# A change to a kernel

A Trainium2 kernel in raw Bass. Each change is traced through the code before it is run; then its result is given, and at the end why.

## The inputs

From the reference program:

~~~python
D_MODEL = 1024
BATCH = 1
SEQ = 256
DEPTH = 2
GRID_W = 64
CTX_LEN = 256
N_MIXERS = 2
EPS = 1e-6
MLA_HEADS = 16
Q_LORA = 512
KV_LORA = 256
QK_NOPE = 64
QK_ROPE = 32
V_HEAD = 64
ROPE_THETA = 10000.0
Q_BLOCK = 128
SSD_EXPAND = 2
SSD_INNER = SSD_EXPAND * D_MODEL
SSD_HEADDIM = 64
SSD_HEADS = SSD_INNER // SSD_HEADDIM
SSD_GROUPS = 4
SSD_STATE = 128
SSD_CONV = 5
SSD_CONV_DIM = SSD_INNER + 2 * SSD_GROUPS * SSD_STATE
SSD_IN_DIM = SSD_INNER + SSD_CONV_DIM + 2 * SSD_HEADS
CHUNK = 128
FFN_HIDDEN = ((8 * D_MODEL // 3 + 255) // 256) * 256
kernel_name = "hybrid_mla_ssd_diffusion_block"
_drawn_inputs = setup_inputs
def setup_inputs(seed: int = 0) -> dict:
    key = jax.random.key(seed)
    ks = jax.random.split(key, 32)
    NA = (DEPTH + 1) // 2
    NB = DEPTH // 2
    f32 = jnp.float32
    nrm = lambda k, shape, s: jax.random.normal(k, shape, f32) * s
    gain = lambda k, shape: 1.0 + 0.02 * jax.random.normal(k, shape, f32)
    dt0 = jnp.exp(jax.random.uniform(ks[22], (NB, 2, SSD_HEADS), f32, math.log(1e-3), math.log(1e-1)))
    return {
        "x": nrm(ks[0], (BATCH, SEQ, D_MODEL), 1.0),
        "c": nrm(ks[1], (BATCH, D_MODEL), 1.0),
        "ctx": nrm(ks[2], (BATCH, CTX_LEN, D_MODEL), 1.0),
        "c_ctx": nrm(ks[3], (D_MODEL,), 1.0),
        "ada_w": nrm(ks[4], (DEPTH, D_MODEL, 6 * D_MODEL), D_MODEL ** -0.5),
        "ada_b": nrm(ks[5], (DEPTH, 6 * D_MODEL), 0.02),
        "norm_mix": gain(ks[6], (DEPTH, D_MODEL)),
        "norm_ffn": gain(ks[7], (DEPTH, D_MODEL)),
        "ffn_w1": nrm(ks[8], (DEPTH, D_MODEL, FFN_HIDDEN), D_MODEL ** -0.5),
        "ffn_w3": nrm(ks[9], (DEPTH, D_MODEL, FFN_HIDDEN), D_MODEL ** -0.5),
        "ffn_w2": nrm(ks[10], (DEPTH, FFN_HIDDEN, D_MODEL), FFN_HIDDEN ** -0.5),
        "mla_w_in": nrm(ks[11], (NA, D_MODEL, Q_LORA + KV_LORA + QK_ROPE), D_MODEL ** -0.5),
        "mla_q_norm": gain(ks[12], (NA, Q_LORA)),
        "mla_w_uq": nrm(ks[13], (NA, Q_LORA, MLA_HEADS * (QK_NOPE + QK_ROPE)), Q_LORA ** -0.5),
        "mla_kv_norm": gain(ks[14], (NA, KV_LORA)),
        "mla_w_ukv": nrm(ks[15], (NA, KV_LORA, MLA_HEADS * (QK_NOPE + V_HEAD)), KV_LORA ** -0.5),
        "mla_w_o": nrm(ks[16], (NA, MLA_HEADS * V_HEAD, D_MODEL), (MLA_HEADS * V_HEAD) ** -0.5),
        "ssd_w_in": nrm(ks[17], (NB, D_MODEL, SSD_IN_DIM), D_MODEL ** -0.5),
        "ssd_conv_w": nrm(ks[18], (NB, SSD_CONV, SSD_CONV_DIM), SSD_CONV ** -0.5),
        "ssd_conv_b": nrm(ks[19], (NB, SSD_CONV_DIM), 0.02),
        "ssd_dt_bias": dt0 + jnp.log(-jnp.expm1(-dt0)),
        "ssd_a_log": jnp.log(jax.random.uniform(ks[20], (NB, 2, SSD_HEADS), f32, 1.0, 16.0)),
        "ssd_d": gain(ks[21], (NB, SSD_HEADS)),
        "ssd_norm": gain(ks[23], (NB, SSD_INNER)),
        "ssd_w_o": nrm(ks[24], (NB, SSD_INNER, D_MODEL), SSD_INNER ** -0.5),
        "final_norm": gain(ks[25], (D_MODEL,)),
    }
def setup_inputs(seed=0):
    import zlib
    import numpy as np
    out = dict(_drawn_inputs(seed))
    spreads = {}
    factors = {'norm_mix': 4.543,
     'norm_ffn': 2.882,
     'mla_q_norm': 8.0,
     'mla_kv_norm': 8.0,
     'ssd_conv_b': 25.156,
     'ssd_d': 64.0,
     'ssd_norm': 36.174,
     'final_norm': 8.308}
    for name, (base, spread) in spreads.items():
        noise = np.random.default_rng([zlib.crc32(name.encode()), seed]).standard_normal(out[name].shape)
        drawn = base * np.exp(spread * noise) if base else spread * noise
        out[name] = __import__('jax').numpy.asarray(drawn.astype(out[name].dtype))
    for name, factor in factors.items():
        out[name] = (out[name] * factor).astype(out[name].dtype)
    return out
~~~

## The kernel

This version passes the check below. Parts that the changes do not touch are left out, as marked.

~~~python
import numpy as np
D = 1024
CTX = 256
LAT = 256
TOK = CTX + LAT
KD = D // 128
HEADS = 16
ROPE = 32
QKD = 96
KQ = 512 // 128
KKV = 256 // 128
HID = 2816
KH = HID // 128
# ... lines 14 to 17 left out
INNER = 2048
KI = INNER // 128
EPS = 1e-6
GRID_W = 64
PAR = {}
# ... lines 23 to 40 left out
SO = ZS + 16
F1 = SO + 2 * KD
# ... lines 43 to 50 left out
RING = 4
# ... lines 52 to 68 left out
NORM_K = [8, 2, 4, 8, 8, 0, 8, 8]
SPLIT = {3: (5, 6, 7), 4: (7,)}
NB = [sum(k for v, k in enumerate(NORM_K[:w]) if v not in SPLIT and v != 2) for w in range(len(NORM_K) + 1)]
DONE = [len([v for v in range(w) if v not in SPLIT]) for w in range(len(NORM_K) + 1)]
# ... lines 73 to 82 left out
ADD1, ADD2, ADD3, ADD4 = 11, 20, 28, 36
# ... lines 84 to 90 left out
def program(nc, a, out):
# ... lines 92 to 96 left out
    MUL, ADD, SUB = ALU.mult, ALU.add, ALU.subtract
    ds = bass.ds
    with ExitStack() as fixed:
        def sb(name, shape, dt=f32, stack=fixed):
            return stack.enter_context(nc.sbuf_tensor(name, shape, dt))
        def sem(name):
            return fixed.enter_context(nc.semaphore(name))
        X = sb("residual", [128, KD, TOK])
        raw = [sb(f"raw{i}", [128, 1024]) for i in range(RING)]
        wh = [sb(f"w_hi{i}", [128, 1024], f32r) for i in range(RING)]
        wl = [sb(f"w_lo{i}", [128, 1024], f32r) for i in range(RING)]
        T = sb("scratch", [128, 8, 512])
# ... lines 109 to 115 left out
        mod = [sb(f"mod{i}", [128, 48, 2]) for i in range(2)]
        gain = [sb(f"gain{i}", [128, 8, 2]) for i in range(4)]
        crow = sb("silu_c_rows", [128, 2, 1024])
        eps_q = sb("eps_q", [128, 1])
        bank = [fixed.enter_context(nc.psum_tensor(f"bank{i}", [128, 512], f32)) for i in range(8)]
# ... lines 121 to 124 left out
        with ExitStack() as ph:
            Hmh, Hml = (sb(f"mla_h_{p}", [128, KD, TOK], f32r, ph) for p in ("hi", "lo"))
# ... lines 127 to 131 left out
            cnh, cnl = (sb(f"c_normed_{p}", [128, KQ + KKV, TOK], f32r, ph) for p in ("hi", "lo"))
# ... lines 133 to 136 left out
            q_root, q_scale, q_neg = (sb(f"q_{p}", [128, 4], f32, ph) for p in ("root", "scale", "neg"))
            probs = sb("probs", [128, 3, 512], f32, ph)
            P2, rtmp = (T[:, 5:8, :], probs), T[:, 4, 0:LAT]
            PT = sb("probs_t", [128, 6, 256], f32, ph)
            mx, nm, ssum, rs_ = (sb(f"softmax_{p}", [128, 4], f32, ph) for p in ("max", "negmax", "sum", "inv"))
            def halves(O, j, u, r):
                return O[64 * u:64 * u + 64, ds(j, 1), :].rearrange("p o (s h t) -> p (o s) h t", s=2, h=2)[:, :, r, :]
        with ExitStack() as ph:
            H0h, H0l = (sb(f"ffn0_h_{p}", [128, KD, TOK], f32r, ph) for p in ("hi", "lo"))
            U0h, U0l = (sb(f"ffn0_hidden_{p}", [128, KH, TOK], f32r, ph) for p in ("hi", "lo"))
            vec_w = [T[:, 4 + 2 * r:6 + 2 * r, :].rearrange("p a n -> p (a n)") for r in range(2)]
            vec_prod = sb("matvec_products", [128, 1024], f32, ph)
        with ExitStack() as ph:
            et = misc
            cbf, cbb = X[:, :, 0:128], X[:, :, 128:256]
            with ExitStack() as ph2:
                H1h, H1l = (sb(f"ssd_h_{p}", [128, KD, TOK], f32r, ph2) for p in ("hi", "lo"))
# ... lines 154 to 157 left out
            with ExitStack() as ph2:
                hf = sb("h_space", [128, 2 * KD, TOK], f32, ph2)
                xs2 = sb("xs", [128, 3, GW], f32, ph2)
                hst = sb("state", [128, 2, 2, GW], f32, ph2)
            with ExitStack() as ph2:
                Hyh, Hyl = (sb(f"y_{p}", [128, KI, LAT], f32r, ph2) for p in ("hi", "lo"))
            sb("ssd_space", [128, 12304], f32, ph)
            with ExitStack() as ph2:
                ysplit = sb("y_split", [128, 4, INNER], f32r, ph2)
            xtok = sb("x_tok", [128, 4, INNER], f32, ph)
            Bt = sb("B_tok", [128, 4, GROUPS, 128], f32, ph)
            CT = sb("C_T", [128, GROUPS, LAT], f32, ph)
            zs = sb("z_gate", [128, KI, LAT], f32, ph)
            dt = sb("dt", [128, 4, 64], f32, ph)
            dtA = sb("dtA", [128, 4, 64], f32, ph)
            w6 = sb("state_w", [128, 6, SH], f32, ph)
            E = sb("decay", [128, GH, 128], f32, ph)
            Y = sb("y_tok", [128, 4, GW], f32, ph)
            def squared(g):
                return crow[:, 0 if g == 0 else 1, :]
            def hyh(k):
                at = GW * (k // 4) + LAT * (k % 2)
                return ysplit[:, k % 4 // 2, at:at + LAT]
            def hyl(k):
                at = GW * (k // 4) + LAT * (k % 2)
                return ysplit[:, 2 + k % 4 // 2, at:at + LAT]
            xsf = (T[:, 0, :], T[:, 1, :], tab[:, TAB["cos"]:NTAB], xs2[:, 0, :], xs2[:, 1, :], xs2[:, 2, :])
            def mask_at(d_):
                return hf[:, 0:KD, 128 * d_:128 * d_ + 128]
# ... lines 187 to 195 stand in the diff
        ones_set, silu_c = sem("ones_set"), sem("silu_c_done")
        ada_first = [sem(f"ada_first{i}") for i in range(ADA0 // 2)]
        ada_used = sem("ada_used")
        crow_in, crow_silu, vec_used, vec_out, vec_bias = (sem(x) for x in ("crow_in", "crow_silu", "vec_used", "vec_out", "vec_bias"))
        vec_in = [sem(f"vec_in{i}") for i in range(2)]
        row_cp, row_tr, mod_ev, mod_done = sem("row_copied"), sem("row_turned"), sem("mod_out"), sem("mod_done")
        sq_ready, sq_used, root, inv = sem("sq_ready"), sem("sq_used"), sem("rms_root"), sem("rms_inv")
        x_sq, gate_sq, gate_acc, sum_done = (sem(x) for x in ("x_squared", "gate_squared", "gate_summed", "sum_done"))
        nx, nodd = sem("over_rms"), sem("normed_odd")
        nv, nhi, nlo = sem("normed"), sem("normed_hi"), sem("normed_lo")
        proj_out = sem("proj_out")
        kr_part, kr_done = sem("kr_part"), sem("kr_done")
        q_nope, q_raw, q_ctx, q_perm, rope_part, q_rope = (sem(x) for x in ("q_nope", "q_raw", "q_ctx", "q_swapped", "rope_part", "q_roped"))
        cq_lo, kr_cp, q_rcp = sem("cq_lo"), sem("kr_copied"), sem("q_rcp")
        k_mm, k_out, v_out, v_mm = sem("k_mm"), sem("k_out"), sem("v_out"), sem("v_mm")
        dt_cp, dt_tr = sem("dt_copied"), sem("dt_turned")
        s_mm, maxed, nmax, exp_done, rcp, p_norm = (sem(x) for x in ("scores_mm", "maxed", "negmax", "exp_done", "sum_inv", "p_norm"))
        pt_mm, pt_out, o_mm, o_hi, o_lo = (sem(x) for x in ("pt_mm", "pt_out", "o_mm", "o_hi_", "o_lo_"))
        added, half_out = sem("added"), sem("half_out")
        h_sq, h_sum, h_root, h_inv, h_nv, h_nx, h_odd, h_hi, h_lo = (sem(x) for x in (
            "half_squared", "half_summed", "half_root", "half_inv", "half_normed", "half_over_rms", "half_odd", "half_hi", "half_lo"))
        silu_done, hid_f, hid_hi, hid_lo = (sem(x) for x in ("silu_done", "hid_f", "hid_hi", "hid_lo"))
        up_zero, conv_up, conv_init, conv_tap, conv_y, conv_tr, conv_ev, bt_cp = (sem(x) for x in (
            "up_zero", "conv_up", "conv_init", "conv_tap", "conv_y", "conv_tr", "conv_ev", "bt_copied"))
        dt_dve, dt_act, cum_mm, cum_exp = (sem(x) for x in ("dt_dve", "dt_act", "cum_mm", "cum_exp"))
        w6_done = sem("state_w_done")
        cb_mm, cb_done = sem("cb_mm"), sem("cb_done")
        xs_f, st_mm = sem("xs_f"), sem("states_mm")
        st_cp, st_dec, st_sum, off_mm = (sem(x) for x in ("st_copied", "st_dec", "st_sum", "off_mm"))
        mk_f, mk_b, dec_mm, dec_exp, gb, gd, wf = (sem(x) for x in (
# ... lines 226 to 231 stand in the diff
        out_done, stored = sem("out_done"), sem("stored")
        block = fixed.enter_context(nc.Block())
        @block.sync
        def _(sp):
            def load(n, s, dst_cols, src):
                if late(n, RING):
                    sp.wait_ge(w_lo, n - RING + 1)
                sp.dma_start(raw[s % RING][:, 0:dst_cols], src).then_inc(raw_loaded[s % RING], 16)
            def one(name, t):
                return a[name][ds(t, 1), :, :].rearrange("o p n -> (o p) n")
# ... lines 242 to 251 left out
            sp.dma_start(X[:, :, :], a["xT"]).then_inc(x_in, 16)
# ... lines 253 to 337 left out
            sp.wait_ge(stored, 16 * KD)
        @block.gpsimd
        def _(pool):
# ... lines 341 to 344 left out
            def accumulate(w, n):
                b = SQ[w]
                pool.wait_ge(sum_done, DONE[w])
                for k in range(1, pooled(w)):
# ... lines 349 to 352 left out
                    nc.gpsimd.tensor_tensor(T[:, ACC[w], 0:n], before, T[:, (b + k) % 2, 0:n], ADD).then_inc(sq_used, 2 if k == 1 else 1)
            def over_rms(w, src, c0, c1):
                pool.wait_ge(inv, DONE[w] + 1)
                for k in range(1, NORM_K[w], 2):
                    if k >= 5:
                        pool.wait_ge(nlo, NB[w] + k - 3)
                    nc.gpsimd.tensor_tensor(T[:, 6 + k // 2 % 2, 0:c1 - c0], src(k), T[:, 5, 0:c1 - c0], MUL).then_inc(nx, 1)
            def over_rms_half(w):
                for h, (_, c0, c1) in enumerate(HALF):
                    b = 2 * (w - 3) + h
                    pool.wait_ge(h_inv, b + 1)
                    for k in range(1, KD, 2):
                        if k >= 5:
                            pool.wait_ge(h_lo, 8 * b + k - 3)
                        nc.gpsimd.tensor_tensor(T[:, 6 + k // 2 % 2, c0:c1], X[:, k, c0:c1], T[:, 5, c0:c1], MUL).then_inc(h_nx, 1)
# ... lines 368 to 382 left out
            pool.wait_ge(hid_lo, KH)
            accumulate(4, TOK)
            over_rms_half(4)
            pool.wait_ge(added, ADD2)
            pool.wait_ge(w_used, BC)
# ... lines 388 to 424 left out
            def add_skip(m):
# ... lines 426 to 429 left out
                nc.gpsimd.tensor_tensor(y, y, T[:, 7, :], ADD).then_inc(yx, 1)
            pool.wait_ge(w_used, ZS)
# ... lines 432 to 444 left out
            for m in range(8):
                skip_x(m)
                if m < 5:
                    weigh_x(m + 3)
                add_skip(m)
                if m < 5:
                    backward(m + 3)
                    mask_forward(m + 3)
                if m in (5, 7):
                    pool.wait_ge(gate_sq, 2 if m == 5 else 3)
                    if m == 7:
# ... lines 456 to 462 stand in the diff
            A = nc.scalar.activation
            def hi(n, s):
                if isinstance(n, int) and n >= NBLK:
                    return
                act.wait_ge(raw_loaded[s % RING], 4 * (n - s % RING) + 16)
                if late(n, RING):
                    act.wait_ge(w_used, n - RING + 1)
                c = COLS[s]
                A(wh[s % RING][:, 0:c], raw[s % RING][:, 0:c], ACT.Copy).then_inc(w_hi, 1)
            def square(w, k, src):
# ... lines 473 to 475 left out
                else:
                    act.wait_ge(sum_done, DONE[w])
                A(T[:, m % 2, 0:src.shape[-1]], src, ACT.Square).then_inc(sq_ready, 1)
            def squares(w, m, q0, c0):
                act.wait_ge(added, q0 + m + 1)
                square(w, m, X[:, m, c0:TOK])
            def rms(w, n, dim):
                act.wait_ge(sum_done, DONE[w] + 1)
                if w >= 1:
                    act.wait_ge(inv, DONE[w])
                A(T[:, 4, 0:n], bank[NORM_BANK[w]][:, 0:n], ACT.Sqrt, bias=eps[:, 0:1], scale=1.0 / dim).then_inc(root, 1)
            def sqrt_table(i):
                A(spare[:, i:i + 1], eps[:, 0:1], ACT.Sqrt)
            def square_half(w, i, m, h, count):
                act.wait_ge(added, count)
                _, c0, c1 = HALF[h]
                A(T[:, SQ_AT[w, m], c0:c1], X[:, m, c0:c1], ACT.Square).then_inc(h_sq, 1)
            def rms_half(w, h):
                _, c0, c1 = HALF[h]
                act.wait_ge(h_sum, 2 * (w - 3) + h + 1)
                A(T[:, 4, c0:c1], bank[6 + h][:, 0:256], ACT.Sqrt, bias=eps[:, 0:1], scale=1.0 / D).then_inc(h_root, 1)
            def his_half(w, h, ks, hdst, gn, shift):
                m, c0, c1 = HALF[h]
                b = 2 * (w - 3) + h
                for k in ks:
                    if k % 2 == 0:
                        act.wait_ge(h_nv, 4 * b + k // 2 + 1)
                        A(hdst[:, k, c0:c1], T[:, 2 + k // 2 % 2, c0:c1], ACT.Identity, bias=shift(k, m)).then_inc(h_hi, 1)
                    else:
                        act.wait_ge(h_nx, 4 * b + k // 2 + 1)
                        v = T[:, 6 + k // 2 % 2, c0:c1]
                        A(v, v, ACT.Identity, bias=shift(k, m), scale=gn(k, m)).then_inc(h_odd, 1)
                        act.wait_ge(h_odd, 4 * b + k // 2 + 1)
                        A(hdst[:, k, c0:c1], v, ACT.Copy).then_inc(h_hi, 1)
# ... lines 510 to 527 left out
            def his(w, groups, hdst, shift, ks=None):
                t0 = groups[0][1]
                for k in ks or range(NORM_K[w]):
                    act.wait_ge(nv, NB[w] + k + 1)
# ... lines 532 to 538 left out
            def his_shared(w, groups, hdst, gn, shift):
                t0, t1 = groups[0][1], groups[-1][2]
                for k in range(NORM_K[w]):
                    if k % 2 == 0:
                        act.wait_ge(nv, NB[w] + k + 2)
                        for m, c0, c1 in groups:
                            v = T[:, 2 + k // 2 % 2, c0 - t0:c1 - t0]
                            if shift is None:
                                ins = A(hdst(k, c0, c1), v, ACT.Copy)
                            else:
                                ins = A(hdst(k, c0, c1), v, ACT.Identity, bias=shift(k, m))
                    else:
                        act.wait_ge(nx, ODD[w] + k // 2 + 1)
                        for m, c0, c1 in groups:
                            v = T[:, 6 + k // 2 % 2, c0 - t0:c1 - t0]
                            if shift is None:
                                ins = A(v, v, ACT.Copy, scale=gn(k, m))
                            else:
                                ins = A(v, v, ACT.Identity, bias=shift(k, m), scale=gn(k, m))
                        ins.then_inc(nodd, 1)
                        act.wait_ge(nodd, ODD[w] + k // 2 + 1)
                        ins = A(hdst(k, t0, t1), T[:, 6 + k // 2 % 2, 0:t1 - t0], ACT.Copy)
                    ins.then_inc(nhi, 1)
            act.wait_ge(par_in, 16)
            act.wait_ge(ones_set, 1)
            A(scm[:, :, 0:2].rearrange("p k s -> p s k"), par[:, 0:16].rearrange("p (s k) -> p s k", s=2), ACT.Silu).then_inc(silu_c, 1)
# ... lines 565 to 567 left out
            for k in range(KD):
                A(T[:, k, :], X[:, k, :], ACT.Square).then_inc(x_sq, 1)
# ... lines 570 to 577 left out
            A(crow[:, :, :], crow[:, :, :], ACT.Silu).then_inc(crow_silu, 1)
            whole = [(0, 0, TOK)]
            for t in range(7):
                act.wait_ge(w_used, IN + t + 1)
                if t == 2:
                    A(kf[64:96, 0, :], bank[0][64:96, :], ACT.Copy).then_inc(proj_out, 1)
                elif t < 2:
                    square(1, t, bank[t % 2][:, :])
                    A(cq[:, t, :], bank[t % 2][:, :], ACT.Copy).then_inc(proj_out, 1)
                else:
                    k = t - 3
                    square(2, k, bank[t % 2][:, :])
                    A(cnh[:, KKV + k, :], bank[t % 2][:, :], ACT.Copy, scale=par[:, PAR["q_norm"] + k:PAR["q_norm"] + k + 1]).then_inc(proj_out, 1)
# ... lines 591 to 595 left out
                if t == 5:
                    for b in range(1, 4):
                        A(kf[64:96, b, :], kf[64:96, 0, :], ACT.Copy).then_inc(kr_cp, 1)
            for g in range(8):
                if g < 7:
                    act.wait_ge(v_mm, g + 1)
                else:
                    act.wait_ge(w_used, VB + 2)
                A(v[:, g // 2, 512 * (g % 2):512 * (g % 2) + 512], bank[2 + g % 4][:, :], ACT.Copy).then_inc(v_out, 1)
# ... lines 605 to 645 left out
            def exps(i, p):
# ... lines 647 to 656 left out
                else:
                    for t in range(2):
                        act.wait_ge(nmax, 4 * i + t + 3)
                        A(P[:, 2, 256 * t:256 * t + 256], bank[4][:, 256 * t:256 * t + 256], ACT.Exp,
                          bias=nm[:, 2 + t:3 + t], scale=q_scale[:, t:t + 1], accum_out=ssum[:, 2 + t:3 + t]).then_inc(exp_done, 1)
# ... lines 662 to 703 left out
            def hidden(j, g, u, nt, U, n, s):
                act.wait_ge(w_used, n + 1)
                if late(g, 2):
                    act.wait_ge(hid_f, g - 1)
                A(T[:, u, 0:nt], bank[2 + 2 * u][:, 0:nt], ACT.Silu).then_inc(silu_done, 1)
                hi(n + 4, s + 4)
                hi(n + 5, s + 5)
                act.wait_ge(hid_f, g + 1)
                A(U[:, ds(j, 1), :].rearrange("p o t -> p (o t)"), T[:, 2 + u, 0:nt], ACT.Copy).then_inc(hid_hi, 1)
# ... lines 713 to 725 left out
            def conv(t, n, s, u, kind):
                seg = slice(1, 2) if kind == "C" else slice(0, 2)
                o = bank[2 + t if kind == "B" and t >= 2 else u]
                act.wait_ge(w_used, n + 1)
                if late(t, 2):
                    act.wait_ge(conv_tap, 4 * t - 4)
                if kind == "C":
                    A(up[:, u, 1, 2:258], o[:, 256:512], ACT.Copy).then_inc(conv_up, 1)
                else:
                    A(up[:, u, :, 2:258], o[:, :].rearrange("p (s t) -> p s t", s=2), ACT.Copy).then_inc(conv_up, 1)
                act.wait_ge(conv_up, t + 1)
                acc = T[:, u, :].rearrange("p (s t) -> p s t", s=2)[:, seg, :]
                A(acc, up[:, u, seg, 0:256], ACT.Identity, bias=par[:, ds(PAR["conv_b"] + t, 1)],
                  scale=par[:, ds(PAR["conv_w"] + 5 * t, 1)]).then_inc(conv_init, 1)
# ... lines 740 to 745 left out
                if kind == "C":
                    A(CT[:, t - 4:t - 3, :], acc, ACT.Silu).then_inc(conv_y, 1)
                    return
                y = T[:, 2 + u, :].rearrange("p (s t) -> p s t", s=2)[:, seg, :]
                A(y, acc, ACT.Silu).then_inc(conv_y, 1)
                if kind == "B":
                    act.wait_ge(conv_y, t + 1)
                    A(BT[:, t, :], T[:, 2 + u, 256:512], ACT.Copy).then_inc(bt_cp, 1)
            for t in range(8):
                conv(t, BC + t, BC + t, t % 2, "BC"[t // 4])
            act.wait_ge(w_used, DT + 1)
            A(dtT[:, :], bank[4][0:64, :], ACT.Copy).then_inc(dt_cp, 1)
# ... lines 758 to 761 left out
            A(V_[:, 2, :], V_[:, 1, :], ACT.Exp, scale=-1.0).then_inc(dt_act, 1)
# ... lines 763 to 773 left out
            def z_out(t):
                act.wait_ge(w_used, ZS + t + 1)
                A(zs[:, t, :], bank[z_bank(t)][:, 0:LAT], ACT.Copy).then_inc(z_cp, 1)
                hi(ZS + t + 4, ZS + t + 4)
            def z_silu(g):
                act.wait_ge(z_cp, 4 * g + 4)
                z = zs[:, 4 * g:4 * g + 4, :]
                A(z, z, ACT.Silu).then_inc(z_done, 1)
# ... lines 782 to 789 left out
            def start_state(e):
# ... lines 791 to 793 left out
                A(hst[:, e % 2, 0, :], bank[0][:, :], ACT.Copy).then_inc(st_cp, 1)
# ... lines 795 to 805 left out
            def gated_his(g):
                act.wait_ge(yt_done, 2 * g + 2)
                act.wait_ge(xs_f, 6 * g + 6)
                for k in range(4 * g, 4 * g + 4):
                    A(hyh(k), zs[:, k, :], ACT.Copy, scale=par[:, PAR["ssd_norm"] + k:PAR["ssd_norm"] + k + 1]).then_inc(hy_hi, 1)
# ... lines 811 to 823 left out
            for m in range(8):
# ... lines 825 to 833 left out
                else:
                    hi(SO + 2 * m - 8, SO + 2 * m - 8)
                    hi(SO + 2 * m - 7, SO + 2 * m - 7)
                if m < 5:
                    mask_backward(m + 3)
                if m in (1, 3, 5):
                    z_silu((m + 1) // 2)
            sqrt_table(3)
            gated_his(3)
            square_gated(3)
# ... lines 844 to 850 stand in the diff
                    n = SO + 12 + (1, 2, 4, 5).index(m)
                    hi(n, n)
                if m == 6:
                    hi(SO + 16, SO + 16)
# ... lines 855 to 867 stand in the diff
                    hi(G1 + 3 * m + r + RING, G1 + 3 * m + r + RING)
                squares(7, m, ADD3, CTX)
            rms(7, LAT, D)
        @block.vector
        def _(dve):
            V = nc.vector
            def lo(n, s):
                if isinstance(n, int) and n >= NBLK:
                    return
                dve.wait_ge(w_hi, n + 1)
                c = COLS[s]
                V.tensor_tensor(wl[s % RING][:, 0:c], raw[s % RING][:, 0:c], wh[s % RING][:, 0:c].bitcast(f32), SUB).then_inc(w_lo, 1)
            def inverse_root(w, n):
                dve.wait_ge(root, DONE[w] + 1)
                V.reciprocal(T[:, 5, 0:n], T[:, 4, 0:n]).then_inc(inv, 1)
            def norm(w, src, nk, groups, gn, hdst, ldst, shift, between=lambda k: None):
                b = NB[w]
                t0, t1 = groups[0][1], groups[-1][2]
                if w:
                    inverse_root(w, t1 - t0)
                dve.wait_ge(inv, DONE[w] + 1)
                shared = w in SHARED
                slot = (lambda k: 2 + k // 2 % 2) if shared else (lambda k: 2 + k % 2)
                def value(k):
                    if k >= (4 if shared else 2):
                        dve.wait_ge(nlo, b + k - (3 if shared else 1))
                    for m, c0, c1 in groups:
                        ins = V.scalar_tensor_tensor(T[:, slot(k), c0 - t0:c1 - t0], src(k, c0, c1), gn(k, m),
                                                     T[:, 5, c0 - t0:c1 - t0], MUL, MUL)
                    ins.then_inc(nv, 2 if shared else 1)
                def low(k):
                    dve.wait_ge(nhi, b + k + 1)
                    if shared and k % 2:
                        V.tensor_tensor(ldst(k, t0, t1), T[:, 6 + k // 2 % 2, 0:t1 - t0], hdst(k, t0, t1).bitcast(f32), SUB).then_inc(nlo, 1)
                        return
                    for m, c0, c1 in groups:
                        v, h = T[:, slot(k), c0 - t0:c1 - t0], hdst(k, c0, c1).bitcast(f32)
                        if shift is None:
                            ins = V.tensor_tensor(ldst(k, c0, c1), v, h, SUB)
                        else:
                            ins = V.scalar_tensor_tensor(ldst(k, c0, c1), v, shift(k, m), h, ADD, SUB)
                    ins.then_inc(nlo, 1)
                if shared:
                    value(0)
                    for k in range(0, nk, 2):
                        if k + 2 < nk:
                            value(k + 2)
                        low(k)
                        low(k + 1)
                    return
                between(-1)
                value(0)
                for k in range(1, nk):
                    between(k - 1)
                    value(k)
                    low(k - 1)
                between(nk - 1)
                low(nk - 1)
# ... lines 926 to 930 left out
            def ada_out(g, layer, it):
                dve.wait_ge(row_tr, g + 1)
                V.tensor_tensor(mod[layer][:, ds(4 * it, 4), :], bank[7][:, 256:384].rearrange("p (m c) -> p m c", c=32)[:, :, 0:2],
                                par[:, ds(PAR["ada_b"] + 48 * layer + 4 * it, 4)].unsqueeze(2).to_broadcast([128, 4, 2]), ADD).then_inc(mod_ev, 1)
# ... lines 935 to 943 left out
            def bias(layer, t0, t1, vectors):
                dve.wait_ge(vec_used, vectors)
                ab = par[:, PAR["ada_b"] + 48 * layer + t0:PAR["ada_b"] + 48 * layer + t1]
                V.tensor_tensor(mod[layer][:, t0:t1, :], mod[layer][:, t0:t1, :],
                                ab.unsqueeze(2).to_broadcast([128, t1 - t0, 2]), ADD).then_inc(vec_bias, 1)
            def gains(which, layer, chunk, name, ready, groups, k):
                dve.wait_ge(ready, groups)
                g = par[:, PAR[name] + 8 * layer:PAR[name] + 8 * layer + 8]
                V.scalar_tensor_tensor(gain[which][:, :, :], mod[layer][:, 8 * chunk:8 * chunk + 8, :], 1.0,
                                       g.unsqueeze(2).to_broadcast([128, 8, 2]), ADD, MUL).then_inc(mod_done, 1)
# ... lines 954 to 972 left out
            for t in range(7):
                if t >= 3:
                    k = t - 3
                    dve.wait_ge(proj_out, t + 1)
                    V.scalar_tensor_tensor(cnl[:, KKV + k, :], bank[t % 2][:, :], par[:, PAR["q_norm"] + k:PAR["q_norm"] + k + 1],
                                           cnh[:, KKV + k, :].bitcast(f32), MUL, SUB).then_inc(cq_lo, 1)
                lo(IN + t + RING, IN + t + RING)
                if t == 2:
                    dve.wait_ge(inputs_in, 32)
                    dve.wait_ge(proj_out, 3)
                    V.tensor_tensor(rtmp[64:96, :], bank[0][96:128, CTX:TOK], tab[96:128, TAB["sin"]:TAB["sin"] + LAT], MUL).then_inc(kr_part, 1)
                    V.tensor_tensor(kf[64:96, 0, CTX:TOK], kf[64:96, 0, CTX:TOK], tab[64:96, TAB["cos"]:TAB["cos"] + LAT], MUL).then_inc(kr_part, 1)
                    dve.wait_ge(kr_part, 2)
                    V.tensor_tensor(kf[64:96, 0, CTX:TOK], kf[64:96, 0, CTX:TOK], rtmp[64:96, :], ADD).then_inc(kr_done, 1)
# ... lines 987 to 994 left out
            for v in range(len(VEC_IN), VEC_HEADS):
                if v == VEC_HEADS - 1:
                    dve.wait_ge(root, DONE[2] + 1)
                    V.reciprocal(q_scale[:, :], q_root[:, :]).then_inc(inv, 1)
                    dve.wait_ge(inv, DONE[2] + 1)
# ... lines 1000 to 1004 left out
            def rotate(g, b):
# ... lines 1006 to 1009 left out
                V.tensor_tensor(rope_c[:, :], qr[:, CTX:TOK], tabv("cos", LAT), MUL).then_inc(rope_part, 1)
# ... lines 1011 to 1149 left out
            def hidden(j, g, u, nt, Uh, Ul, n, s):
                lo(n + 4, s + 4)
                dve.wait_ge(w_used, n + 2)
                dve.wait_ge(silu_done, g + 1)
                if late(g, 2):
                    dve.wait_ge(hid_lo, g - 1)
                V.tensor_tensor(T[:, 2 + u, 0:nt], bank[3 + 2 * u][:, 0:nt], T[:, u, 0:nt], MUL).then_inc(hid_f, 1)
                lo(n + 5, s + 5)
                dve.wait_ge(hid_hi, g + 1)
                V.tensor_tensor(Ul[:, ds(j, 1), :].rearrange("p o t -> p (o t)"), T[:, 2 + u, 0:nt],
                                Uh[:, ds(j, 1), :].rearrange("p o t -> p (o t)").bitcast(f32), SUB).then_inc(hid_lo, 1)
# ... lines 1161 to 1216 left out
            V.tensor_scalar(V_[:, 3, :], V_[:, 2, :], 1.0, None, ADD).then_inc(dt_dve, 1)
            dve.wait_ge(dt_dve, 3)
            V.tensor_scalar(V_[:, 5, :], V_[:, 3, :], -1.0, None, ADD).then_inc(dt_dve, 1)
# ... lines 1220 to 1222 left out
            V.tensor_tensor(V_[:, 5, :], V_[:, 5, :], V_[:, 1, :], ADD).then_inc(dt_dve, 1)
# ... lines 1224 to 1226 left out
            V.tensor_tensor(V_[:, 4, :], V_[:, 4, :], V_[:, 1, :], ADD).then_inc(dt_dve, 1)
# ... lines 1228 to 1234 left out
            V.scalar_tensor_tensor(dt[:, :, :].rearrange("p t h -> p (t h)"), V_[:, 0, :], 0.0, V_[:, 4, :], ALU.max, ADD).then_inc(dt_dve, 1)
# ... lines 1236 to 1259 left out
            def states(e):
# ... lines 1261 to 1270 left out
                V.tensor_tensor(hst[:, e % 2, 1, :], T[:, 6, :], bank[1][:, :], ADD).then_inc(st_sum, 1)
            def carried(e):
                g, d_ = divmod(e, 2)
                for z in range(2):
# ... lines 1275 to 1282 left out
                    else:
# ... lines 1284 to 1288 left out
                        V.tensor_tensor(y, y, T[:, 6, :], ADD).then_inc(y_off, 1)
# ... lines 1290 to 1305 left out
            def add_diagonal(m):
# ... lines 1307 to 1310 left out
                V.tensor_tensor(y, y, bank[4][:, :], ADD).then_inc(y_done, 1)
# ... lines 1312 to 1317 left out
            def gated_los(g):
                for k in range(4 * g, 4 * g + 4):
                    dve.wait_ge(hy_hi, k + 1)
                    V.scalar_tensor_tensor(hyl(k), zs[:, k, :], par[:, PAR["ssd_norm"] + k:PAR["ssd_norm"] + k + 1],
                                           hyh(k).bitcast(f32), MUL, SUB).then_inc(hy_lo, 1)
            def scale_add(m):
                dve.wait_ge(w_used, SO + (5 + m if m < 4 else 2 * m + 2))
                V.tensor_tensor(T[:, 2 + m % 2, 0:LAT], bank[SO_BANK[m]][:, 0:LAT], T[:, 5, 0:LAT], MUL).then_inc(so_scaled, 1)
                dve.wait_ge(so_scaled, m + 1)
                V.scalar_tensor_tensor(X[:, m, CTX:TOK], T[:, 2 + m % 2, 0:LAT], mod[1][:, 16 + m, 0:1],
                                       X[:, m, CTX:TOK], MUL, ADD).then_inc(added, 1)
# ... lines 1329 to 1347 left out
                lo(ZS + 7 + 2 * m, ZS + 7 + 2 * m)
                if m in (2, 4, 6):
                    gated_los(m // 2 - 1)
                gate(m)
                if m < 6:
                    carried(m + 2)
            lo(SO + 6, SO + 6)
            gated_los(3)
            for n in range(7, 12):
                lo(SO + n, SO + n)
# ... lines 1358 to 1365 stand in the diff
                    lo(SO + 16, SO + 16)
# ... lines 1367 to 1379 stand in the diff
                add(G1 + 3 * m + 3, m, m % 2, 1, 5, xlat)
                lo(G1 + 3 * m + 2 + RING, G1 + 3 * m + 2 + RING)
            dve.wait_ge(added, ADD4)
            dve.wait_ge(root, DONE[7] + 1)
            V.reciprocal(T[:, 5, 0:LAT], T[:, 4, 0:LAT]).then_inc(inv, 1)
            dve.wait_ge(inv, DONE[7] + 1)
            for k in range(KD):
                V.scalar_tensor_tensor(yout[:, k, :], X[:, k, CTX:TOK], par[:, PAR["final"] + k:PAR["final"] + k + 1],
                                       T[:, 5, 0:LAT], MUL, MUL).then_inc(out_done, 1)
        @block.tensor
        def _(pe):
            mm = nc.tensor.matmul
            def three(o, lh, ll, rh, rl, first, final):
                mm(o, lh, rl, start=first, stop=False)
                mm(o, lh, rh, start=False, stop=False)
                return mm(o, ll, rh, start=False, stop=final)
            def tile(n, s, o, h, l, k0, nk, first, final):
                pe.wait_ge(w_lo, n + 1)
                for k in range(nk):
                    w = slice(128 * k, 128 * k + 128)
                    last = three(o, wh[s % RING][:, w], wl[s % RING][:, w], h(k0 + k), l(k0 + k),
                                 first and k == 0, final and k == nk - 1)
                return last
            def pair(n, outs, h, l, nk, per, base):
                pe.wait_ge(w_lo, n + 2 * per)
                for k in range(nk):
                    pe.wait_ge(nlo, base + k + 1)
                    r, w = divmod(k, 8)
                    w = slice(128 * w, 128 * w + 128)
                    for i, o in enumerate(outs):
                        sl = (n + per * i + r) % RING
                        last = three(o, wh[sl][:, w], wl[sl][:, w], h(k), l(k), k == 0, k == nk - 1)
                        if k == nk - 1 and i == 0:
                            last.then_inc(w_used, per)
                last.then_inc(w_used, per)
# ... lines 1415 to 1435 left out
            def half_pair(w, n, outs, hh_, hl_, h):
                _, c0, c1 = HALF[h]
                pe.wait_ge(w_lo, n + 2)
                for k in range(KD):
                    pe.wait_ge(h_lo, 8 * (2 * (w - 3) + h) + k + 1)
                    ws = slice(128 * k, 128 * k + 128)
                    for i, o in enumerate(outs):
                        sl = (n + i) % RING
                        last = three(o[:, c0:c1], wh[sl][:, ws], wl[sl][:, ws], hh_[:, k, c0:c1], hl_[:, k, c0:c1], k == 0, k == KD - 1)
                        if h and k == KD - 1:
                            last.then_inc(w_used, 1)
            def four_halves(w, n, outs, hh_, hl_):
                half_pair(w, n, outs[0:2], hh_, hl_, 0)
                half_sum(w, 1)
                if w == 3:
                    pe.wait_ge(added, 10)
# ... lines 1452 to 1454 left out
            def norm_sum(w, n):
                b, K = SQ[w], NORM_K[w]
                pe.wait_ge(root, DONE[w])
                pe.wait_ge(sq_used, b + K - 1 - USED[w])
                mm(bank[NORM_BANK[w]][:, 0:n], ones[:, :], T[:, ACC[w], 0:n], start=True, stop=False)
                pe.wait_ge(sq_ready, b + K)
                mm(bank[NORM_BANK[w]][:, 0:n], ones[:, :], T[:, (b + K - 1) % 2, 0:n], start=False, stop=True).then_inc(sum_done, 1)
# ... lines 1462 to 1483 left out
            for t in range(1, 7):
# ... lines 1485 to 1492 left out
                if t >= 2:
                    tile(IN + t, IN + t, bank[t % 2][:, :], lambda k: Hmh[:, k, :], lambda k: Hml[:, k, :], 0, 8,
                         True, True).then_inc(w_used, 1)
# ... lines 1496 to 1501 left out
            pe.wait_ge(w_lo, VB + 2)
            pe.wait_ge(nlo, NB[2])
            for g in range(8):
# ... lines 1505 to 1507 left out
                for k in range(KKV):
                    sl = (VB + k) % RING
                    last = three(bank[2 + g % 4][:, :], cnh[:, k, tk], cnl[:, k, tk], wh[sl][:, c], wl[sl][:, c], k == 0, k == KKV - 1)
                    if g == 7:
                        last.then_inc(w_used, 1)
                if g < 7:
                    last.then_inc(v_mm, 1)
                if g == 0:
                    b = SQ[2]
                    pe.wait_ge(root, DONE[2])
# ... lines 1518 to 1653 left out
            def ffn(j, g, u, nt, h, l, n, s, kwait):
                if kwait is not None:
                    for b, count in ((silu_done, g - 1), (hid_f, g - 1)):
                        if g >= 2:
                            pe.wait_ge(b, count)
                    pair(n, (bank[2 + 2 * u][:, 0:nt], bank[3 + 2 * u][:, 0:nt]), h, l, KD, 1, kwait)
                    return
                if late(g, 2):
                    pe.wait_ge(silu_done, g - 1)
                tile(n, s, bank[2 + 2 * u][:, 0:nt], h, l, 0, 8, True, True).then_inc(w_used, 1)
                if late(g, 2):
                    pe.wait_ge(hid_f, g - 1)
                tile(n + 1, s + 1, bank[3 + 2 * u][:, 0:nt], h, l, 0, 8, True, True).then_inc(w_used, 1)
# ... lines 1667 to 1714 left out
            last.then_inc(w_used, 1)
# ... lines 1716 to 1748 left out
            def z_tile(t):
                if t >= 2:
                    pe.wait_ge(z_cp, t - 1 if t < 4 else t)
                tile(ZS + t, ZS + t, bank[z_bank(t)][:, 0:LAT], lambda k: H1h[:, k, CTX:TOK],
                     lambda k: H1l[:, k, CTX:TOK], 0, 8, True, True).then_inc(w_used, 1)
# ... lines 1754 to 1800 left out
            def out_part(n, m, w0, k0, nk, first, final):
                pe.wait_ge(w_lo, SO + n + 1)
                sl = (SO + n) % RING
                for k in range(nk):
                    pe.wait_ge(hy_lo, k0 + k + 1)
                    w = slice(128 * (w0 + k), 128 * (w0 + k) + 128)
                    last = three(bank[SO_BANK[m]][:, 0:LAT], wh[sl][:, w], wl[sl][:, w], hyh(k0 + k), hyl(k0 + k),
                                 first and k == 0, final and k == nk - 1)
                if w0 + nk == 8:
                    last.then_inc(w_used, 1)
            def out_tile(n):
                m, r = SO_ORDER[n]
                if r == 0:
                    ready = {0: (st_sum, 8), 1: (st_sum, 8), 2: (off_rd, 16), 3: (off_rd, 16), 4: (z_cp, 16),
                             5: (dec_exp, 16), 6: (yt_done, 8), 7: (added, ADD2 + 1)}[m]
# ... lines 1816 to 1846 left out
                    out_part(4 + m, m, w0, 8 + w0, 4, False, final)
            pe.wait_ge(dec_exp, 16)
            pe.wait_ge(root, DONE[5])
            pe.wait_ge(gate_acc, 2)
            for g in (0, 3):
                if g:
                    pe.wait_ge(gate_sq, GROUPS)
                for f in range(4):
                    last = mm(bank[6][:, 0:LAT], ones[:, :], squared(g)[:, 256 * f:256 * f + 256],
                              start=g + f == 0, stop=g + f == 6)
# ... lines 1857 to 1869 stand in the diff
            norm_sum(7, LAT)
def tiles(w, cols=128):
    k, m = w.shape
    return np.ascontiguousarray(w.reshape(k // 128, 128, m // cols, cols).transpose(2, 1, 0, 3).reshape(m // cols, 128, -1))
def columns(v):
    return v.reshape(-1, 128).T
def swap_halves():
    return np.concatenate([np.arange(8, 16), np.arange(0, 8), np.arange(24, 32), np.arange(16, 24)])
def shape_tables():
    i = np.arange(128)
# ... lines 1880 to 1884 left out
    inv = (10000.0 ** (-np.arange(8, dtype=np.float32) * 2.0 / 16)).astype(np.float32)
    for axis, pos in ((0, tok // GRID_W), (1, tok % GRID_W)):
        ang = (pos.astype(np.float32)[None, :] * inv[:, None]).astype(np.float32)
# ... lines 1888 to 1894 left out
def lay_out(i):
    o = {}
    o["xT"] = np.concatenate([i["ctx"][0], i["x"][0]], axis=0).T.reshape(KD, 128, TOK).transpose(1, 0, 2)
# ... lines 1898 to 1947 left out
~~~

## The check

Each version is built for the chip and then run in the instruction-level simulator with its race detector on. The run must end, and the outputs must be finite and agree with the reference within bounds. A version can fail by a data race, a semaphore race, a deadlock, NaN or inf, wrong values, a read of memory that it has not written, or a refusal by the build. The simulator fills memory that was never written with NaN and refuses most reads of bytes that still belong to an earlier tile. The race detector takes semaphore waits and drains, with what follows from them, as order. Queue order serves between TensorE's matmuls and transposes, except in the row-tile case below; on another engine it does not order a compute instruction's write after an earlier compute instruction's read, whatever the distance. It also counts as data races, when nothing orders them, two engines on one PSUM bank and 32-partition quadrant, reads included; two matmuls from different row tiles of one tiling mode into one bank and quadrant; and two Pool instructions in which different Q7 cores both read or both write the same 16 partitions, the cores being counted from each operand's start partition. A wait on an engine's compute instruction covers its earlier compute instructions. Most reads of SBUF or PSUM bytes last written under another tensor's name are refused, padding included.

## Change 1, to the kernel above

~~~diff
--- before.py
+++ after.py
@@ -187,9 +187,10 @@
             def weights_at(u):
                 return hf[:, KD:2 * KD, 128 * u:128 * u + 128]
         with ExitStack() as ph:
-            H2h, H2l = (sb(f"ffn1_h_{p}", [128, KD, LAT], f32r, ph) for p in ("hi", "lo"))
+            H2h, H2l = (sb(f"ffn1_h_{p}", [128, KD, LAT + 2], f32r, ph) for p in ("hi", "lo"))
             U1h, U1l = (sb(f"ffn1_hidden_{p}", [128, KH, LAT], f32r, ph) for p in ("hi", "lo"))
             yout = sb("y_out", [128, KD, LAT], f32, ph)
+            shift_out = sb("shift_out", [128, 2, 2], f32, ph)
         raw_loaded = [sem(f"raw_loaded{i}") for i in range(RING)]
         w_hi, w_lo, w_used = sem("w_hi"), sem("w_lo"), sem("w_used")
         par_in, x_in, inputs_in = sem("par_in"), sem("x_in"), sem("inputs_in")
@@ -226,6 +227,7 @@
             "masked_forward", "masked_backward", "dec_mm", "dec_exp", "g_backward", "g_done", "w_f32"))
         z_cp, z_done = sem("z_copied"), sem("z_done")
         hy_hi, hy_lo, so_scaled = sem("gated_hi"), sem("gated_lo"), sem("out_scaled")
+        h2_hi, h2_lo, f1_scaled, f3_scaled = sem("gained_hi"), sem("gained_lo"), sem("first_scaled"), sem("third_scaled")
         off_rd, y_off = sem("off_read"), sem("y_off_done")
         dg_mm, dx, yx, y_done, yt_mm, yt_done = (sem(x) for x in (
             "diag_mm", "dx", "y_dx", "y_done", "yt_mm", "yt_done"))
@@ -456,7 +458,6 @@
                         pool.wait_ge(gate_acc, 1)
                     nc.gpsimd.tensor_tensor(squared(0), squared(0), squared(1), ADD).then_inc(gate_acc, 1)
             accumulate(6, LAT)
-            over_rms(6, lambda k: X[:, k, CTX:TOK], CTX, TOK)
             accumulate(7, LAT)
         @block.scalar
         def _(act):
@@ -844,7 +845,12 @@
             for n in range(8, 12):
                 hi(SO + n, SO + n)
             rms(5, LAT, INNER)
-            xlat = [(0, CTX, TOK)]
+            act.wait_ge(hy_lo, KI)
+            A(H2h[:, :, LAT:LAT + 2], mod[1][:, 24:32, :], ACT.Copy).then_inc(h2_hi, 1)
+            def gained_hi(m):
+                act.wait_ge(added, ADD2 + m + 1)
+                A(H2h[:, m, 0:LAT], X[:, m, CTX:TOK], ACT.Copy, scale=gain[3][:, m, 0:1]).then_inc(h2_hi, 1)
+            gained_hi(0)
             squares(6, 0, ADD2, CTX)
             for m in range(1, 8):
                 if m in (1, 2, 4, 5):
@@ -855,13 +861,21 @@
                     hi(SO + 17, SO + 17)
                 if m == 7:
                     hi(SO + 18, SO + 18)
+                gained_hi(m)
                 squares(6, m, ADD2, CTX)
             hi(SO + 19, SO + 19)
             rms(6, LAT, D)
-            his_shared(6, xlat, lambda k, c0, c1: H2h[:, k, :], lambda k, m: gain[3][:, k, m:m + 1], lambda k, m: mod[1][:, 24 + k, m:m + 1])
+            def hidden_scaled(j, g, u, n, s):
+                hi(n + 4, s + 4)
+                act.wait_ge(f1_scaled, 2 * j + 2)
+                act.wait_ge(hid_f, g - 1)
+                A(T[:, u, 0:LAT], T[:, 6 + u, 0:LAT], ACT.Silu, bias=shift_out[:, u, 0:1]).then_inc(silu_done, 1)
+                hi(n + 5, s + 5)
+                act.wait_ge(hid_f, g + 1)
+                A(U1h[:, ds(j, 1), :].rearrange("p o t -> p (o t)"), T[:, 2 + u, 0:LAT], ACT.Copy).then_inc(hid_hi, 1)
             with act.Fori(0, KH // 2) as i:
                 for u in range(2):
-                    hidden(2 * i + u, KH + 2 * i + u, u, LAT, U1h, F1 + 4 * i + 2 * u, F1 + 2 * u)
+                    hidden_scaled(2 * i + u, KH + 2 * i + u, u, F1 + 4 * i + 2 * u, F1 + 2 * u)
             sqrt_table(4)
             for m in range(8):
                 for r in range(3):
@@ -1358,8 +1372,16 @@
             inverse_root(5, LAT)
             dve.wait_ge(inv, DONE[5] + 1)
             xlat = [(0, CTX, TOK)]
+            dve.wait_ge(h2_hi, 1)
+            V.tensor_tensor(H2l[:, :, LAT:LAT + 2], mod[1][:, 24:32, :], H2h[:, :, LAT:LAT + 2].bitcast(f32), SUB).then_inc(h2_lo, 1)
+            def gained_lo(m):
+                dve.wait_ge(h2_hi, m + 2)
+                V.scalar_tensor_tensor(H2l[:, m, 0:LAT], X[:, m, CTX:TOK], gain[3][:, m, 0:1], H2h[:, m, 0:LAT].bitcast(f32),
+                                       MUL, SUB).then_inc(h2_lo, 1)
             for m in range(8):
                 scale_add(m)
+                if m:
+                    gained_lo(m - 1)
                 if m in (1, 2, 3, 4):
                     lo(SO + 11 + m, SO + 11 + m)
                 if m == 5:
@@ -1367,13 +1389,30 @@
                     lo(SO + 17, SO + 17)
                 if m == 6:
                     lo(SO + 18, SO + 18)
+            gained_lo(7)
             lo(SO + 19, SO + 19)
-            dve.wait_ge(added, ADD3)
-            norm(6, lambda k, c0, c1: X[:, k, c0:c1], 8, xlat, lambda k, m: gain[3][:, k, m:m + 1],
-                 lambda k, c0, c1: H2h[:, k, :], lambda k, c0, c1: H2l[:, k, :], lambda k, m: mod[1][:, 24 + k, m:m + 1])
+            inverse_root(6, LAT)
+            dve.wait_ge(inv, DONE[6] + 1)
+            def hidden_scaled(j, g, u, n, s):
+                dve.wait_ge(w_used, n + 1)
+                dve.wait_ge(silu_done, g - 1)
+                V.tensor_tensor(T[:, 6 + u, 0:LAT], bank[2 + 2 * u][:, 0:LAT], T[:, 5, 0:LAT], MUL).then_inc(f1_scaled, 1)
+                V.tensor_copy(shift_out[:, u, 0:1], bank[2 + 2 * u][:, LAT:LAT + 1]).then_inc(f1_scaled, 1)
+                lo(n + 4, s + 4)
+                dve.wait_ge(w_used, n + 2)
+                dve.wait_ge(hid_lo, g - 1)
+                V.tensor_tensor(T[:, 2 + u, 0:LAT], bank[3 + 2 * u][:, 0:LAT], T[:, 5, 0:LAT], MUL).then_inc(f3_scaled, 1)
+                V.tensor_copy(shift_out[:, u, 1:2], bank[3 + 2 * u][:, LAT:LAT + 1]).then_inc(f3_scaled, 1)
+                lo(n + 5, s + 5)
+                dve.wait_ge(f3_scaled, 2 * j + 2)
+                dve.wait_ge(silu_done, g + 1)
+                V.scalar_tensor_tensor(T[:, 2 + u, 0:LAT], T[:, 2 + u, 0:LAT], shift_out[:, u, 1:2], T[:, u, 0:LAT], ADD, MUL).then_inc(hid_f, 1)
+                dve.wait_ge(hid_hi, g + 1)
+                V.tensor_tensor(U1l[:, ds(j, 1), :].rearrange("p o t -> p (o t)"), T[:, 2 + u, 0:LAT],
+                                U1h[:, ds(j, 1), :].rearrange("p o t -> p (o t)").bitcast(f32), SUB).then_inc(hid_lo, 1)
             with dve.Fori(0, KH // 2) as i:
                 for u in range(2):
-                    hidden(2 * i + u, KH + 2 * i + u, u, LAT, U1h, U1l, F1 + 4 * i + 2 * u, F1 + 2 * u)
+                    hidden_scaled(2 * i + u, KH + 2 * i + u, u, F1 + 4 * i + 2 * u, F1 + 2 * u)
             for m in range(8):
                 lo(G1 + 3 * m + RING, G1 + 3 * m + RING)
                 lo(G1 + 3 * m + 1 + RING, G1 + 3 * m + 1 + RING)
@@ -1857,13 +1896,25 @@
             last.then_inc(sum_done, 1)
             for n in range(8, 16):
                 out_tile(n)
-            norm_sum(6, LAT)
-            h2 = (lambda k: H2h[:, k, :]), (lambda k: H2l[:, k, :])
+            def gained_tile(n, s, o, first):
+                pe.wait_ge(w_lo, n + 1)
+                for k in range(KD):
+                    if first:
+                        pe.wait_ge(h2_lo, k + 2)
+                    w = slice(128 * k, 128 * k + 128)
+                    last = three(o[:, 0:LAT + 2], wh[s % RING][:, w], wl[s % RING][:, w], H2h[:, k, :], H2l[:, k, :], k == 0, k == KD - 1)
+                last.then_inc(w_used, 1)
             for j in range(2):
-                ffn(j, KH + j, j, LAT, *h2, F1 + 2 * j, F1 + 2 * j, NB[6] if j == 0 else None)
+                gained_tile(F1 + 2 * j, F1 + 2 * j, bank[2 + 2 * j], j == 0)
+                if j == 0:
+                    norm_sum(6, LAT)
+                gained_tile(F1 + 2 * j + 1, F1 + 2 * j + 1, bank[3 + 2 * j], False)
             with pe.Fori(1, KH // 2) as i:
                 for u in range(2):
-                    ffn(2 * i + u, KH + 2 * i + u, u, LAT, *h2, F1 + 4 * i + 2 * u, F1 + 2 * u, None)
+                    pe.wait_ge(f1_scaled, 4 * i + 2 * u - 2)
+                    gained_tile(F1 + 4 * i + 2 * u, F1 + 2 * u, bank[2 + 2 * u], False)
+                    pe.wait_ge(f3_scaled, 4 * i + 2 * u - 2)
+                    gained_tile(F1 + 4 * i + 2 * u + 1, F1 + 2 * u + 1, bank[3 + 2 * u], False)
             pe.wait_ge(hid_lo, 2 * KH)
             for m in range(8):
                 w2(ADD3, m, G1 + 3 * m, LAT, lambda k: U1h[:, k, :], lambda k: U1l[:, k, :])
~~~

### Trace

1. Hunks in order.
 - SBUF: `H2h, H2l` widen to `LAT + 2` columns; `shift_out` [128, 2, 2] is added.
 - Semaphores: `h2_hi`, `h2_lo`, `f1_scaled`, `f3_scaled`.
 - Pool: `over_rms(6)` goes.
 - Scalar: shift columns and `gained_hi(m)` write `H2h`; `his_shared(6)` goes; `hidden_scaled` reads T[6+u].
 - Vector: `gained_lo`; `norm(6)` becomes `inverse_root(6)`; `hidden_scaled` reads banks 2..5.
 - Tensor: `gained_tile` of 258 columns; `norm_sum(6)` sits between the first two tiles.

2. Arithmetic. The old h was X·gain·inv + shift. Now the matmul gives W·(gain·X) in columns 0..255 and W·shift in 256 and 257. Multiplying by T[5] and adding column 256 is the same value, since inv depends on the token only. Column 256 is `mod[1][:, 24:32, 0]`, the old `m = 0` index. `A(..., ACT.Silu, bias=shift_out[:, u, 0:1])` gives silu(in + shift1), as the skill's ScalarE page states. The vector step computes (T[2+u] + shift3)·T[u]. The low part is X·gain minus the high part. Values agree.

3. Operands. An output of 258 fp32 is 1032 bytes, inside a 2 KiB bank. Vector reads have one PSUM tensor each. Scalars are [128, 1]. No narrow PSUM write appears.

4. SBUF overlay: who still uses the bytes of `H2h/H2l`, now written earlier? Relative to the phase base, each is 8·258·4 = 8256 bytes, so the pair spans 0..16512. U1h runs to 39040, U1l to 61568, `yout` to 69760, `shift_out` to 69776. At the base lay `ssd_h` and then `h_space` (masks, weights). `ysplit` starts at 12304·4 = 49216, so the early writes miss it.
 The first write follows `act.wait_ge(hy_lo, KI)`. The last `hy_lo` is in `gated_los(3)`, after `gate(7)`, and needs `gated_his(3)`, which waits `yt_done` 8. Decay matmuls reading the masks and diagonal matmuls reading the weights precede that, as do the z tiles. The old users are finished.

5. U1l and `shift_out` overlap `ysplit`, which PE reads through `hyh`/`hyl`. Their first writes follow `dve.wait_ge(w_used, n + 1)` with n = F1, a count that PE reaches only after all out tiles. Closed.

6. Written before read? PE reads `H2h[:, k, :]`, all 258 columns. The shift columns are `h2_hi` 1 and `h2_lo` 1; gained m is count m+2. `pe.wait_ge(h2_lo, k + 2)` covers slab k: k = 0 needs 2, k = 7 needs 9. Each low write follows its high write. Later tiles follow in PE order.
 `mod[1]` column 1 is also copied. `bias` and `gains` handle both columns together, and no mod writes are printed between `gated_los(3)` and the loop; the lines issuing layer 1's vectors are left out. `hy_lo` 16 covers earlier Vector work.

7. Ring and deadlock before the loop's end. F1 = SO + 16.
 Vector m = 1: `scale_add(1)`, then `gained_lo(0)` needs `h2_hi` 2, from `gained_hi(0)`, needing only `added` ADD2+1.
 m = 4: `gained_lo(3)` needs Scalar's trip 3, needing `added` ADD2+4; then lo(SO+15) needs hi in trip 5, which needs `scale_add(4)`, already issued.
 m = 5: lo(SO+16) needs Scalar's trip 6, behind `gained_hi(5)` and square 5, which need `scale_add(5)`, issued before.
 m = 6: lo(SO+18) needs trip 7, behind `gained_hi(6)`; `scale_add(6)` is earlier.
 After: `gained_lo(7)`, lo(SO+19), needing w_used SO+16 from out tile 15, whose weights came at m = 4. No cycle.
 `inverse_root(6)` needs root, thus PE's `norm_sum(6)`, behind tile F1, which needs w_lo SO+17 and h2_lo 9; both precede the root wait.

8. Suspicion: does tile F1 write bank 2 while `scale_add` still reads it? The `h2_lo` wait of 2 only implies `scale_add(1)`. But `pe.wait_ge(w_lo, F1 + 1)` needs lo(SO+16), issued after `scale_add(5)`. So banks of m = 0..5 are free. Tile 7 reuses m = 0's bank, as its `(added, ADD2 + 1)` wait suggests.
 Only m = 6 remains. Its bank is the one released by `yt_done`, while m = 2, 3 take those released by `off_rd`. The SO_BANK table is left out. With states in banks 0 and 1, the off pair being 2 and 3 would be natural; the printed lines do not show m = 6 in bank 2. Banks 3..5 start after h2_lo 9, hence after `scale_add(7)`.

9. `norm_sum(6)` bank: NORM_BANK is left out. The gated sum uses bank 6, and its read is covered by root DONE[6]. Nothing printed places it in bank 2.

10. Hidden loop, j = 0, g = 22. Vector waits silu_done 21, reached in the first FFN; it writes T[6] and `shift_out`, f1_scaled = 2. Scalar waits f1_scaled 2, hid_f 21, writes T[0], silu_done 23. Vector waits hid_lo 21, writes T[2], f3_scaled = 2; waits f3_scaled 2 and silu_done 23, hid_f 23. Scalar copies, hid_hi 23; Vector hid_lo 23.
 Middle j = 10: PE waits f1_scaled 18, which is j = 8 done: 2·9 = 18. The f3 wait matches. Last j = 21: 40 is j = 19. Right.

11. Reuse within the loop. T[6+u] and shift column 0 are read by Silu of g−2; silu_done g−1 covers it. T[u] is read by the multiply of g−2; hid_f g−1 covers it. T[2+u] and shift column 1 are read by Vector and Scalar of g−2; hid_lo g−1 covers those, since it comes after the hid_hi wait. Same-engine reads back wait f3_scaled 2j+2.
 Weight order: hi(n+4) needs tile n; hi(n+5) follows Silu, which needs only f1_scaled; Vector issues lo(n+4) after that product. PE's next bank-2 tile needs lo(n+4) and the older f1 count. No cycle.

12. First use of T[6], T[7]: Pool's `add_skip(7)` reads T[7]. Its later `gate_acc` is awaited by PE (`pe.wait_ge(gate_acc, 2)`), which leads through sums and root to Vector. T[2..3] from `scale_add` are covered by `added`, squares and root. T[5] is rewritten after that same root wait.

13. The printed norm 7 code waits on none; it uses root and inv, and inv still gets one increment from `inverse_root(6)`. `rms(7)` waits inv DONE[7], met.

14. Weighing. No fault follows from the printed lines. The riskiest new access is the write of bank 2 by tile F1 during the last `scale_add`s, closed for m up to 5 by `pe.wait_ge(w_lo, n + 1)` and for 6 by the likely bank table. The early `H2h` write is closed by `act.wait_ge(hy_lo, KI)`. The forecast is a pass, with a bank race as the alternative.

Verdict before the run: it passes the check (chance of passing: 80 in 100).

### Result

The version passed the check. It also gave the right result on a Trainium2 chip.

## Why change 1 passed

A near version failed with a data race:

~~~text
RaceCondition: Single-core race (core 0)
WRITE(scratch) without proper synchronization with prior op WRITE(scratch) which is Pool instruction #158, but this WRITE is only synchronized with Pool instructions through #157.
Prior Instruction I-1013 :  PL TensorTensor wait:S[rms_inv]>=5 out=[dt.float32@scratch_set+3072:[[4096, 128], [1, 256]]] in=[dt.float32@residual_set+768:[[4096, 128], [1, 256]], dt.float32@scratch_set+2560:[[4096, 128], [1, 256]]] op=AluOpType.mult  update:S[over_rms]++1
[cut]
~~~

From that version to this one:

~~~diff
--- before.py
+++ after.py
@@ -459,5 +459,4 @@
                     nc.gpsimd.tensor_tensor(squared(0), squared(0), squared(1), ADD).then_inc(gate_acc, 1)
             accumulate(6, LAT)
-            over_rms(6, lambda k: X[:, k, CTX:TOK], CTX, TOK)
             accumulate(7, LAT)
         @block.scalar
~~~

The most exposed place is scratch T[6]/T[7]. The new Vector line `V.tensor_tensor(T[:, 6 + u, 0:LAT], bank[2 + 2 * u]...` writes where Pool's `over_rms(6, ...)` used to write. The line-up is safe because that Pool call is removed.

The near version keeps it. Its message names the prior write: Pool, `wait:S[rms_inv]>=5`, out at scratch+3072, that is 6·512 or T[6], from residual+768, that is X[1] columns 256 on. This is trip k = 1 of `over_rms` (DONE[6] + 1 = 5). The later write is not printed; likely it is the Vector product for j = 0. That product waits `w_used` and `silu_done`, and Vector passes the same `inv` that releases Pool, so nothing waits for Pool #158. The old consumer chain, `nx` to `his_shared` to `nhi` to `nlo`, is gone. The rule that only semaphore waits and drains, with what follows from them, order two engines is the check's, and the Trainium skill also has engines unsynchronized without semaphores.

With the call gone, the printed earlier Pool use of T[7], `add_skip(7)`, precedes the second `gate_acc` increment. PE's `pe.wait_ge(gate_acc, 2)` leads through the gated sum and root to Vector. The stale call would also wait at k = 5 for `nlo` at NB[6] + 2 = 12, with no norm 6 left to supply it; that hang was not run.

The trace in hindsight. The forecast was right. Step 12 decides it in part: it clears T[7] after `add_skip(7)`, but gives T[6] no account and never ties the removed `over_rms` to the new writes of T[6] and T[7]. Step 13 checks whether the later norm 7 code waits on the removed counts, yet does not mention the `nlo` wait inside that call.

Step 8, "Only m = 6 remains", is false: `scale_add(7)` also follows lo(SO+16), so m = 6 and m = 7 remain; for m = 7 it leaned on a suggestion about m = 0's bank. Step 14 repeats that omission. Step 11's "which needs only f1_scaled" is also false: before the Silu, Scalar waits `act.wait_ge(hid_f, g - 1)` too. That count comes from the multiply of the pass before, so no cycle follows. Steps 8 and 9 rested on the left-out SO_BANK and NORM_BANK. The pass settles in the simulator that no bank conflict was reported there. The correct chip result shows right values in that run. The other counts recompute.

To carry over. When a normalization's consumer is removed and its scratch slots are given to another engine, check that every producer of those slots on other engines is removed too, along with the waits the old chain fed, or is ordered against the new writes.
